# A change to a kernel

A Trainium2 kernel in raw Bass for eight cores. Each change is traced through the code before it is run; then its result is given, and at the end why.

## The inputs

From the reference program:

~~~python
D_MODEL = 1024
BATCH = 1
SEQ = 1024
DEPTH = 2
CHUNK = 64
HEAD_DIM = 64
A_HEADS = 8
A_LEFT_CHUNKS = 8
A_MAX_REL = 256
B_Q_HEADS = 8
B_KV_HEADS = 2
B_GROUP = B_Q_HEADS // B_KV_HEADS
B_WINDOW = 128
B_LEFT_CHUNKS = B_WINDOW // CHUNK - 1
ROPE_THETA = 10000.0
RMS_EPS = 1e-6
WIDTH_A = A_HEADS * HEAD_DIM
WIDTH_B = B_Q_HEADS * HEAD_DIM
KV_WIDTH_B = B_KV_HEADS * HEAD_DIM
SPLITS = (WIDTH_A, WIDTH_A, WIDTH_A, WIDTH_A, WIDTH_B, KV_WIDTH_B, KV_WIDTH_B, WIDTH_B, D_MODEL, D_MODEL)
D_IN = sum(SPLITS)
kernel_name = "hybrid_chunked_relbias_swa_sink_gated_merge"
_drawn_inputs = setup_inputs
def setup_inputs(seed: int = 0) -> dict:
    key = jax.random.key(seed)
    ks = jax.random.split(key, 10)
    x = jax.random.normal(ks[0], (BATCH, SEQ, D_MODEL), jnp.float32)
    offsets = jax.random.randint(ks[1], (BATCH,), 0, 100000, dtype=jnp.int32)
    positions = offsets[:, None] + jnp.arange(SEQ, dtype=jnp.int32)[None, :]
    norm_g = 1.0 + 0.05 * jax.random.normal(ks[2], (DEPTH, D_MODEL), jnp.float32)
    w_in = jax.random.normal(ks[3], (DEPTH, D_MODEL, D_IN), jnp.float32) * D_MODEL ** -0.5
    rel_bias = 0.5 * jax.random.normal(ks[4], (DEPTH, A_HEADS, 2 * A_MAX_REL + 1), jnp.float32)
    sinks = 0.5 * jax.random.normal(ks[5], (DEPTH, B_Q_HEADS), jnp.float32)
    w_a_out = jax.random.normal(ks[6], (DEPTH, WIDTH_A, D_MODEL), jnp.float32) * WIDTH_A ** -0.5
    w_b_out = jax.random.normal(ks[7], (DEPTH, WIDTH_B, D_MODEL), jnp.float32) * WIDTH_B ** -0.5
    w_out = jax.random.normal(ks[8], (DEPTH, D_MODEL, D_MODEL), jnp.float32) * D_MODEL ** -0.5
    final_g = 1.0 + 0.05 * jax.random.normal(ks[9], (D_MODEL,), jnp.float32)
    return {"x": x, "positions": positions, "norm_g": norm_g, "w_in": w_in,
            "rel_bias": rel_bias, "sinks": sinks, "w_a_out": w_a_out,
            "w_b_out": w_b_out, "w_out": w_out, "final_g": final_g}
def setup_inputs(seed=0):
    import zlib
    import numpy as np
    out = dict(_drawn_inputs(seed))
    spreads = {}
    factors = {'norm_g': 6.359, 'sinks': 8.0}
    for name, (base, spread) in spreads.items():
        noise = np.random.default_rng([zlib.crc32(name.encode()), seed]).standard_normal(out[name].shape)
        drawn = base * np.exp(spread * noise) if base else spread * noise
        out[name] = __import__('jax').numpy.asarray(drawn.astype(out[name].dtype))
    for name, factor in factors.items():
        out[name] = (out[name] * factor).astype(out[name].dtype)
    return out
~~~

## The kernel

This version passes the check below. Parts that the changes do not touch are left out, as marked.

~~~python
from collections import namedtuple
from contextlib import ExitStack
import concourse.bass as bass
import numpy as np
from concourse import mybir
F32 = mybir.dt.float32
F32R = mybir.dt.float32r
I32 = mybir.dt.int32
ACT = mybir.ActivationFunctionType
ALU = mybir.AluOpType
CORES = 8
P = 128
DEPTH = 2
# ... lines 14 to 16 left out
HD = 64
HEADS = 8
# ... lines 19 to 23 left out
HALF = HD // 2
# ... lines 25 to 29 left out
KC = D // P
ST = SEQ // P
# ... lines 32 to 38 left out
NA = 3
NB = 5 * P
HT = ([3, 4, 5, 6, 7, 0, 1, 2], [3, 4, 5, 6, 7])
HT0 = (0, len(HT[0]))
ROOTS = [(0, [3], 1), (0, [4], 2), (0, [5], 3), (0, [6, 7], 5), (0, [0, 1, 2], 8),
         (1, [3, 4, 5], 26), (1, [6, 7], 28), (2, [7], 32)]
ROOT1 = 5
SW = (LEFT["A"] + 1) * P
TW = 2 * A_MAX_REL + 1
EXT = SW + P - 1
TAB_STEPS = 17
# ... lines 50 to 53 left out
def plan_units():
    units = []
# ... lines 56 to 66 left out
OF_LAYER = [[t for t in UNITS if t.l == l] for l in range(DEPTH)]
# ... lines 68 to 74 left out
BLOCKS = [[("vA", 0), ("vA", 1), ("kA", 0), ("qA", 0), ("kA", 1), ("qA", 1), ("kA", 2), ("qA", 2), ("vA", 2), ("vA", 3),
# ... lines 76 to 82 left out
NW = len(BLOCKS[0])
W = {(l, *b): l * NW + i for l in range(DEPTH) for i, b in enumerate(BLOCKS[l])}
def block_id(n):
    kind, i = BLOCKS[n // NW][n % NW]
# ... lines 87 to 102 left out
PIECES, PN = [], {}
def add_piece(l, kind, a, b, blocks, tiles):
    PN[l, kind, a, b] = len(PIECES)
    PIECES.append(Piece(len(PIECES), l, kind, a, b, [W[(l, *x)] for x in blocks], tiles))
    return len(PIECES) - 1
def v_pieces(l, half, tiles):
    return [add_piece(l, "V", half, t, [("vA", 2 * half), ("vA", 2 * half + 1)], [t]) for t in tiles]
def k_pieces(l, p, parts=None):
    return [add_piece(l, "K", p, i, [("kA", p)], [None]) for i in parts or range(3 if l == 0 else 2)]
def q_pieces(p):
    return [add_piece(0, "Q", p, i, [("qA", p)], [None]) for i in range(2)]
def kv_pieces(l):
    return [add_piece(l, "KV", 0, a, [("kB", 0), ("vB", 0)], [a, a + 1]) for a in KBT[l][::2]]
def qb_pieces(l, half):
    tiles = ([3, 4], [5, 6], [7]) if l == 0 else ([7],)
    return [add_piece(l, "QB", half, i, [("qB", 2 * half), ("qB", 2 * half + 1)], ts) for i, ts in enumerate(tiles)]
def z_pieces(l):
    if l == 0:
        return [add_piece(0, "Z", b, i, [("zA", b) if b < 4 else ("zB", b - 4)], [None]) for b in range(8) for i in range(2)]
# ... lines 122 to 143 stand in the diff
V_FIRST[1] = [n for t in HT[1] for half in range(2) for n in v_pieces(1, half, [t])]
QA = [add_piece(1, "QA", half, 0, [("qA", 2 * half), ("qA", 2 * half + 1)], [7]) for half in range(2)]
spread(1, QA, -2, -2)
spread(1, k_pieces(1, 0), -1, -1)
spread(1, k_pieces(1, 1), 0, 0)
spread(1, kv_pieces(1), 1, 1)
spread(1, qb_pieces(1, 0), 2, 2)
spread(1, k_pieces(1, 2), 2, 2)
spread(1, k_pieces(1, 3), 3, 3)
spread(1, qb_pieces(1, 1), 4, 4)
Z2 = z_pieces(1)
G2 = [add_piece(1, "G2", br, c, [("gAgB"[2 * br:2 * br + 2], 2 * c), ("gAgB"[2 * br:2 * br + 2], 2 * c + 1)], [7])
      for br in range(2) for c in range(4)]
for i, n in enumerate(Z2 + G2):
    spread(1, [n], 5 + i, 5 + i)
STAGED = ("KV", "QB", "QA", "Z2")
STEP0 = (-2, -2)
LAG_T, LAG_V, LAG_Y = 2, 3, 4
# ... lines 162 to 164 left out
    for s, some in FILL[l].items():
# ... lines 166 to 168 left out
OUT_AT, latest = {}, [-99, -99]
for x in PIECES:
    if x.n in ENDS:
        latest[x.l] = OUT_AT[x.n] = max(latest[x.l], ENDS[x.n] + (x.kind in STAGED))
def rank(kinds):
    no, out = 0, {}
    for x in PIECES:
        if x.kind in kinds:
# ... lines 177 to 179 left out
OUT_NO = rank(("V", "K", "Q", "KV", "QB", "QA", "Z"))
STAGE_NO, ROPE_NO = rank(STAGED), rank(("KV", "QB"))
KV_NO, G2_NO, Z2_NO = rank(("KV",)), rank(("G2",)), rank(("Z2",))
def staged_at(l, s):
# ... lines 184 to 189 stand in the diff
        LAST_PIECE[n] = x.n
for l in range(DEPTH):
    for s in sorted(FILL[l], reverse=True):
        for n, c, _ in FILL[l][s]:
            if c == 0:
                for w in PIECES[n].blocks:
# ... lines 196 to 202 left out
BEFORE1 = W[1, "kA", 1]
for n in range(BEFORE1, LATE1):
    SPLIT_AT[1].setdefault(max(FIRST_USE[n] - 2, -2), []).append(n)
EARLY = 6
# ... lines 207 to 218 left out
O_UNITS = ([(c, t) for c in range(4) for t in ([3, 4, 5], [6, 7])], [(c, [7]) for c in range(4)])
# ... lines 220 to 227 left out
def build(nc, x, positions, norm_g, weights, rel_bias, sinks, final_g, rope_freq, pad, out):
    ctx = ExitStack()
    with ctx:
        base = (nc.sbuf_base + 1023) // 1024 * 1024 - 512
        def at(name, shape, dt, kb):
            return nc.alloc_sbuf_tensor_at(name, shape, dt, offset=base + int(kb * 1024))
        def sem(name):
            return ctx.enter_context(nc.semaphore(name))
        def wait(eng, s, value):
            if value > 0:
                eng.wait_ge(s, value)
        hTb = [at(f"hTb{i}", [P, KC, NB], F32R, 20 * i) for i in range(2)]
        hTa = [at(f"hTa{i}", [P, KC, NA * P], F32R, 40 + 12 * i) for i in range(2)]
# ... lines 241 to 250 left out
        ext = at("ext", [DEPTH * HEADS, EXT], F32, 141)
        norm_row = [at("norm_row0", [P, D], F32, 96), at("norm_row1", [P, D], F32, 182)]
        k_st = [[[at(f"k0{q}{u}", [P, SEQ], F32R, (128, 160)[q] + 4 * u) for u in range(2)] for q in range(2)],
                [[at(f"k1{q}{u}", [P, NB], F32R, 40 + 5 * q + 2.5 * u) for u in range(2)] for q in range(HP)]]
# ... lines 255 to 261 stand in the diff
        vb_st = [at("vb0", [P, 6, KV_HEADS, 3, HD], F32R, 52), at("vb1", [P, 2, KV_HEADS, 3, HD], F32R, 183.5)]
        pt = [at(f"pt{i}", [P, 5, 2, P], F32R, 102 + 5 * i) for i in range(2)]
        ptb = [at(f"ptb{i}", [P, 2, 2, 2, P], F32R, 102 + 5 * i) for i in range(2)]
# ... lines 265 to 272 stand in the diff
        yg = [[at("yg_hi", [P, KC, NB], F32R, 136), at("yg_lo", [P, KC, NB], F32R, 156)],
              None]
# ... lines 275 to 286 left out
        cos_t = at("cos_t", [P, ST, HALF], F32, 203)
        sin_t = at("sin_t", [P, ST, HALF], F32, 204)
# ... lines 289 to 300 left out
        ang = at("ang", [P, 2, ST * HALF], F32, 96)
# ... lines 302 to 304 left out
        acc = ctx.enter_context(nc.psum_tensor("acc", [P, 8, 512], F32))
        ext_dram = nc.dram_tensor("ext_dram", [DEPTH * HEADS, EXT + 1], F32, kind="Internal").ap()
# ... lines 307 to 314 left out
        (table_in, rope_in, sinks_in, norm_in, pad_in, gain_in, out_s, ext_ready, ext_out, ident_s, tab, tab_act, no_sq,
         masks_set, bias_set, hi_act, hi_pool, lo_pool, lo_dve, sq_done, ms_in, ms_done, rt_done, rs_done,
         xs_done, ht_ps, ht_hi, ht_lo, pj_done, pj_hi, pj_out, rope_m, rope_o, rt_ps, vb_hi, z2_tanh, z2_out, g2_out,
         qk_done, sk_done, mx_done, ex_done, ri_done, pr_done, tr_done, ph_done, pl_done, av_done, y_half, y_mid, y_done,
         zy_done, yg_h, yg_l, g_done, sig_done, yo_done, mm_done, mt_ps, mg_h, mg_l, o_done, x_new, fin_y) = [
             sem(n) for n in (
                 "table_in rope_in sinks_in norm_in pad_in gain_in out_s ext_ready ext_out ident_s tab tab_act no_sq "
                 "masks_set bias_set hi_act hi_pool lo_pool lo_dve sq_done ms_in ms_done rt_done rs_done "
                 "xs_done ht_ps ht_hi ht_lo pj_done pj_hi pj_out rope_m rope_o rt_ps vb_hi z2_tanh z2_out g2_out "
# ... lines 324 to 332 stand in the diff
            return sum(engine(a) == engine(n) for a in SPLIT_ORDER[:NTH[n] + 1])
        def hi_done(n):
# ... lines 335 to 349 left out
        def used(n):
# ... lines 351 to 353 left out
            kind, b = BLOCKS[l][i]
# ... lines 355 to 394 left out
                return y1[:, b, :]
            return ya[:, b, :] if b < HP else yb[:, b - HP, :]
# ... lines 397 to 403 stand in the diff
            if x.l == 1:
                return slice(320 * x.b, 320 * x.b + 320)
            return slice(0, NA * P) if x.b == 0 else slice(NA * P + 320 * (x.b - 1), NA * P + 320 * x.b)
# ... lines 407 to 427 left out
        def _(sp):
            x_v = x.rearrange("(m p) c -> p m c", p=P)
            def load(n):
                if FORMER[n] is not None:
                    sp.wait_ge(*used(FORMER[n]))
                elif n >= OUT1:
                    sp.wait_ge(av_done, OF_LAYER[1][FIRST_B[1]].g)
                elif n >= NW:
                    sp.wait_ge(o_done, len(O_UNITS[0]))
                    sp.wait_ge(ht_ps, HT0[1] + 2)
                elif n >= 18:
                    sp.wait_ge(av_done, OF_LAYER[0][FIRST_B[0]].g)
                s = slot(n)
                raw = w_raw[:, s] if s < SLOTS else wx_raw[:, s - SLOTS]
                sp.dma_start(raw, weights[n // NW, block_id(n)]).then_inc(w_in[slot(n)], 16)
            def load_x(l, t):
                sp.dma_start(x_tile(l, t), x_v[:, t, :]).then_inc((x_in, x_res)[l][t], 16)
            def load_bias(h):
                sp.wait_ge(bias_out[0 if h < BIAS_BUFS else 1 if h < HEADS else 2], 16)
                sp.dma_start(bias[h % BIAS_BUFS][:, :], bias_dram[h]).then_inc(bias_in[h % BIAS_BUFS], 16)
            def bias_rows(i, first, end):
                src = bass.AP(ext_dram.tensor, first * (EXT + 1) + P - 1, [[EXT + 1, end - first], [-1, P], [1, SW]])
                sp.dma_start(bias_dram[first:end], src).then_inc(bias_out[i], 16)
            load_x(0, HT[0][0])
            sp.dma_start(norm_row[0][:, :], norm_g[0:1].to_broadcast([P, D])).then_inc(norm_in, 16)
# ... lines 453 to 456 left out
            sp.dma_start(table[:, :], rel_bias.rearrange("l h r -> (l h) r")).then_inc(table_in, 16)
# ... lines 458 to 460 left out
            sp.dma_start(nsink, sinks.to_broadcast([P, DEPTH * HEADS])).then_inc(sinks_in, 16)
# ... lines 462 to 464 left out
            sp.dma_start(pad_f[:, :], pad.to_broadcast([P, SEQ])).then_inc(pad_in, 16)
            load_x(0, HT[0][7])
# ... lines 467 to 472 stand in the diff
                load(n)
            for h in range(BIAS_BUFS):
                load_bias(h)
            def steps(l):
                for s in range(STEP0[l], STEPS[l]):
                    for n in LOAD_AT[l].get(s, ()):
                        load(n)
                    if l == 0 and s == -1:
                        bias_rows(1, BIAS_BUFS, HEADS)
                    if l == 0 and s == 12:
                        bias_rows(2, HEADS, DEPTH * HEADS)
                    for h in range(l * HEADS + BIAS_BUFS, (l + 1) * HEADS):
                        former = last_of_head(h - BIAS_BUFS)
                        if former.i == s:
                            sp.wait_ge(mx_done, former.g + 1)
                            load_bias(h)
            steps(0)
            for n in range(LATE0, NW - 2):
                load(n)
                if n == LATE0 + 8:
                    sp.wait_ge(yg_l, 2 * HP)
                    sp.dma_start(norm_row[1][:, :], norm_g[1:2].to_broadcast([P, D])).then_inc(norm_in, 16)
            sp.wait_ge(yo_done, 2 * KC)
            for t in QT[0]:
                load_x(1, t)
            sp.wait_ge(mg_l, KC)
# ... lines 499 to 503 left out
            sp.wait_ge(qk_done, END[1])
            sp.dma_start(g_row[:, :], final_g.to_broadcast([P, D])).then_inc(gain_in, 16)
            for n in range(OUT1 + 4, 2 * NW):
                load(n)
            for half in range(2):
                sp.wait_ge(fin_y, half + 1)
                cols = slice(half * D // 2, (half + 1) * D // 2)
                sp.dma_start(out[:, cols], y_fin[:, cols]).then_inc(out_s, 16)
            sp.wait_ge(out_s, 32)
        @block.gpsimd
        def _(pool):
# ... lines 515 to 520 left out
            def split_hi(n):
                if hi_engine(n) == "pool":
                    raw, hi, _ = w_parts(n)
                    pool.wait_ge(*landed(n))
                    pool.tensor_scalar(hi, raw, 1.0, 1.0, ALU.mult, ALU.mult).then_inc(hi_pool, 1)
            def split_lo(n):
                if lo_engine(n) == "pool":
                    raw, hi, lo = w_parts(n)
                    pool.wait_ge(*hi_done(n))
                    pool.tensor_tensor(lo, raw, hi.bitcast(F32), ALU.subtract).then_inc(lo_pool, 1)
            def split(n):
                split_hi(n)
                split_lo(n)
            n_masks = [0]
            def step(ins):
# ... lines 536 to 547 left out
            def padding():
                pool.wait_ge(pad_in, 16)
                step(pool.tensor_scalar(pad_bc[:, :], pad_f[:, :], 1.0, 1.0, ALU.mult, ALU.mult))
                for i, m in enumerate(QT[0]):
                    step(pool.tensor_scalar(mask_b[0:CHUNK, i, CHUNK:P], pad_bc[0:CHUNK, m * P - CHUNK:m * P].bitcast(F32),
                                            1.0, 1.0, ALU.mult, ALU.mult))
                assert n_masks[0] == MASK_STEPS
# ... lines 555 to 565 left out
            def probs(t):
# ... lines 567 to 571 left out
                    return
                for u in range(2):
                    s = s_pair(t)[:, u, 0:2 * P]
# ... lines 575 to 588 stand in the diff
                    for t in units[FIRST_B[l]:]:
                        if t.i == s + 1:
                            sinks_of(t)
                    if l == 1:
                        for n in SPLIT_AT[l].get(s, ()):
                            split(n)
                    if 0 <= s < len(units):
                        probs(units[s])
# ... lines 597 to 599 left out
                    if l == 0:
                        for n in SPLIT_AT[l].get(s, ()):
                            split(n)
            steps(0)
# ... lines 604 to 611 left out
        def _(pe):
# ... lines 613 to 616 left out
            def h_transposes(l, i):
                pe.wait_ge(xs_done, HT0[l] + i + 1)
# ... lines 619 to 627 left out
            def bank_free(n):
# ... lines 629 to 633 left out
                elif m in OUT_NO:
                    pe.wait_ge(pj_out, OUT_NO[m])
# ... lines 636 to 639 left out
            def piece(n, first, end):
# ... lines 641 to 657 left out
                if end == KC * len(x.tiles):
                    mm.then_inc(pj_done, 1)
            def turn(n):
                x = PIECES[n]
                pe.wait_ge(rope_o, STAGE_NO[n])
                wide = P if x.kind == "KV" else 2 * P
                for cb in range(wide // P):
                    for j in range(len(x.tiles)):
                        mm = pe.transpose(turned(n)[:, cb, j * P:j * P + P],
                                          rc[x.l][:, j * wide + cb * P:j * wide + cb * P + P], ident[:, :])
                mm.then_inc(rt_ps, 1)
            def qk(t):
# ... lines 670 to 674 left out
                if t.which == "A":
                    if t.m == QT[t.l][0] and t.u == 0:
                        pe.wait_ge(pj_out, OUT_NO[PN[0, "Q", t.p, 1]] if t.l == 0 else
                                   max(OUT_NO[PN[1, "QA", t.p // 2, 0]], OUT_NO[PN[1, "K", t.p, 1]]))
                    wait(pe, mx_done, t.g)
# ... lines 680 to 695 left out
                if t.m == QT[t.l][0] and t.p % 2 == 0:
                    half = t.p // 2
                    last = PN[t.l, "QB", half, 2 if t.l == 0 else 0]
                    pe.wait_ge(pj_out, max(OUT_NO[last], OUT_NO[PN[t.l, "KV", 0, 6]]))
                wait(pe, mx_done, t.g if t.i == FIRST_B[t.l] else t.g - 1)
# ... lines 701 to 708 left out
            def tr(t):
                pe.wait_ge(pr_done, t.g + 1)
                for i, (first, k) in enumerate(parts_of(t)):
                    g = GROUP0[t.g] + i
                    wait(pe, pl_done, g - 1)
# ... lines 714 to 723 left out
            def av(t):
                pe.wait_ge(pl_done, GROUP0[t.g + 1])
                wait(pe, y_done, t.g)
                if t.which == "A":
                    pe.wait_ge(pj_out, max(OUT_NO[v_piece(t, m)] for m in t.keys))
# ... lines 729 to 739 left out
            def steps(l):
                units = OF_LAYER[l]
# ... lines 742 to 751 stand in the diff
                        av(units[s - LAG_V])
            def gates_and_branches():
                pe.wait_ge(mx_done, END[0])
                pe.wait_ge(pl_done, GROUP0[END[0]])
                pe.wait_ge(pj_out, max(v for n, v in OUT_NO.items() if PIECES[n].l == 0))
                for i in range(KC):
                    for br, name in enumerate(("gA", "gB")):
                        n = W[0, name, i]
                        pe.wait_ge(*split_done(n))
                        wait(pe, sig_done, 2 * (i - 1) + br + 1)
# ... lines 762 to 771 left out
                    for br in range(2):
                        wait(pe, mm_done, 3 * (i - 1) + br + 1)
# ... lines 774 to 818 left out
            pe.wait_ge(g2_out, len(G2))
# ... lines 820 to 856 left out
        def _(act):
            copy = ACT.Copy
            n_squares = [0]
            def squares(l, t, c0, cols, part):
                wait(act, sq_done, n_squares[0] - 1)
# ... lines 862 to 864 left out
            def root(i):
                l, tiles, _ = ROOTS[i]
# ... lines 867 to 869 left out
            def split_hi(n):
                if hi_engine(n) == "act":
                    raw, hi, _ = w_parts(n)
                    act.wait_ge(*landed(n))
                    act.activation(hi, raw, copy).then_inc(hi_act, 1)
# ... lines 875 to 878 left out
            def evac_hi(n):
                x, ps = PIECES[n], bank(n)
                if x.kind in STAGED:
                    act.wait_ge(rt_ps, STAGE_NO[n])
# ... lines 883 to 889 stand in the diff
                    src = ps[:, 0:256].rearrange("p (j u c) -> p j u c", j=2, u=2)
                    ins = act.activation(v_tile(x.l, x.a, x.tiles[0])[:, :, 0:4:3, :], src, copy)
                elif x.kind == "K":
# ... lines 893 to 897 left out
                elif x.kind == "Q":
                    if x.a == 0:
                        act.wait_ge(ext_out, 16)
# ... lines 901 to 924 left out
                else:
                    b, half = x.a, x.b
# ... lines 927 to 930 left out
                    ins = act.activation(z_act[b % 2][:, 320 * half:320 * half + 320], ps[:, 0:320], ACT.Tanh, scale=0.5)
                ins.then_inc(pj_hi, 1)
            def z2_out_of(n):
                f = PIECES[n].a
                act.wait_ge(rt_ps, STAGE_NO[n])
                act.activation(z_row[:, 2 * f:2 * f + 2, :], turned(n)[:, :, 0:P], copy, scale=0.5).then_inc(z2_out, 1)
            def g2_out_of(n):
                x = PIECES[n]
                act.wait_ge(pj_done, n + 1)
                act.activation(gate_row[x.a][:, 2 * x.b:2 * x.b + 2, :],
                               bank(n)[:, 0:256].rearrange("p (k s) -> p k s", k=2), ACT.Tanh, scale=0.5).then_inc(g2_out, 1)
# ... lines 942 to 948 stand in the diff
                elif x.kind == "Z2":
                    act.wait_ge(pj_done, n + 1)
                    act.wait_ge(rt_ps, STAGE_NO[n] - 1)
                    act.activation(rc[1][:, :], bank(n)[:, 0:256], ACT.Tanh, scale=0.5).then_inc(z2_tanh, 1)
# ... lines 953 to 964 left out
            def p_hi(t):
                wait(act, av_done, t.g - 1)
                for i, (first, k) in enumerate(parts_of(t)):
                    g = GROUP0[t.g] + i
                    act.wait_ge(tr_done, g + 1)
                    if t.which == "A":
                        dst, src = pt[t.g % 2][:, first:first + k, 0, :], tr_bank(g)[:, 0:k * P].rearrange("p (n c) -> p n c", c=P)
# ... lines 972 to 983 left out
            def steps(l):
                units = OF_LAYER[l]
# ... lines 986 to 1009 stand in the diff
                    act.wait_ge(x_in[HT[0][i]], 16)
# ... lines 1011 to 1025 stand in the diff
            for b in range(2 * HP):
                gated_hi(b)
            for i in range(KC):
                for br in range(2):
                    act.wait_ge(g_done, 2 * i + br + 1)
                    wait(act, mm_done, 3 * (i - 1) + (1 if br == 0 else 3))
# ... lines 1032 to 1035 left out
            for f, (c, tiles) in enumerate(O_UNITS[0]):
                act.wait_ge(x_new, f + 1)
                for t in tiles:
# ... lines 1039 to 1066 left out
        def _(dve):
# ... lines 1068 to 1070 left out
            def angle_step(i):
                if i == 0:
                    dve.wait_ge(rope_in, 32)
                    dve.wait_ge(xs_done, len(HT[0]))
                    ins = dve.tensor_copy(pos_f[:, :], pos_i[:, :])
                elif i == 1:
                    ins = dve.tensor_tensor(a0.rearrange("p (m c) -> p m c", m=ST),
                                            pos_f[:, :].unsqueeze(2).to_broadcast([P, ST, HALF]),
                                            freq[:, :].unsqueeze(1).to_broadcast([P, ST, HALF]), ALU.mult)
                elif i == 2:
                    ins = dve.tensor_scalar(tn, a0, 1 / (2 * np.pi), None, ALU.mult)
                elif i == 3:
                    ins = dve.tensor_copy(tn_i, tn)
                elif i == 4:
                    ins = dve.tensor_copy(tn, tn_i)
                elif i < 9:
                    ins = dve.scalar_tensor_tensor(out=a0, in0=tn, scalar=-PI2[i - 5], in1=a0, op0=ALU.mult, op1=ALU.add)
                elif i == 13:
                    ins = dve.tensor_scalar(a1, a0, np.pi / 2, None, ALU.add)
                elif i == 16:
                    ins = dve.tensor_scalar(ang[:, :, :], ang[:, :, :], 3.1415925, -3.1415925, ALU.min, ALU.max)
                else:
                    a = a1 if i > 13 else a0
                    limit, beyond = (-np.pi, ALU.is_lt) if i in (11, 12) else (np.pi, ALU.is_gt)
                    if i in (9, 11, 14):
                        ins = dve.tensor_scalar(wrap[:, :], a, limit, -2 * limit, beyond, ALU.mult)
                    else:
                        ins = dve.tensor_tensor(a, a, wrap[:, :], ALU.add)
                ins.then_inc(tab, 1)
            def bias_rows():
                dve.wait_ge(table_in, 16)
                far = SW - CHUNK * 2 + P - 1 - A_MAX_REL
                dve.tensor_scalar(ext[:, 0:far], table[:, TW - 1:TW].to_broadcast([DEPTH * HEADS, far]),
                                  1 / SCALE, None, ALU.mult).then_inc(ext_ready, 1)
                dve.tensor_scalar(ext[:, far:EXT], table[:, TW - 1:TW - 1 - (EXT - far):-1], 1 / SCALE, None,
                                  ALU.mult).then_inc(ext_ready, 1)
            def inverse_root(i):
                l, tiles, sq = ROOTS[i]
                at_ = slice(tiles[0], tiles[-1] + 1)
                ms, y, t = ssq[:, l, at_], rstd[:, l, at_], rsq[:, l, at_]
                dve.wait_ge(sq_done, sq)
# ... lines 1112 to 1123 left out
            def over_rms(l, i):
                t = HT[l][i]
                dst = xs7[:, :] if l == 1 and t == QT[1][0] else x_tile(l, t)
                dve.scalar_tensor_tensor(out=dst, in0=x_tile(l, t), scalar=rstd[:, l, t:t + 1], in1=norm_row[l][:, :],
                                         op0=ALU.mult, op1=ALU.mult).then_inc(xs_done, 1)
            def h_lo(l, i):
                hi, lo = h_rows(HT[l][i])
# ... lines 1131 to 1133 left out
            def split_lo(n):
                if lo_engine(n) == "dve":
                    raw, hi, lo = w_parts(n)
                    dve.wait_ge(*hi_done(n))
                    dve.tensor_tensor(lo, raw, hi.bitcast(F32), ALU.subtract).then_inc(lo_dve, 1)
            def evac_lo(n):
                x, ps = PIECES[n], bank(n)
                dve.wait_ge(pj_hi, OUT_NO[n])
                if x.kind == "V":
                    v = v_tile(x.l, x.a, x.tiles[0])
                    ins = dve.tensor_tensor(v[:, :, 1:3, :], ps[:, 0:256].rearrange("p (j u c) -> p j u c", j=2, u=2),
                                            v[:, :, 0:4:3, :].bitcast(F32), ALU.subtract)
                elif x.kind == "K":
                    cols = k_cols(x)
                    for u in range(2):
                        k = k_buffer(x)[u]
                        ins = dve.tensor_tensor(k[rows_of(1 - u), cols], ps[rows_of(u), 0:cols.stop - cols.start],
                                                k[rows_of(u), cols].bitcast(F32), ALU.subtract)
                elif x.kind == "Q":
                    cols = slice(320 * x.b, 320 * x.b + 320)
                    for u in range(2):
                        q, src = q_st[0][x.a % 2][u], ps[rows_of(u), 0:320]
                        hi = q[rows_of(u), 0, cols].bitcast(F32)
                        dve.tensor_tensor(q[rows_of(u), 1, cols], src, hi, ALU.subtract)
                        ins = dve.tensor_tensor(q[rows_of(1 - u), 0, cols], src, hi, ALU.subtract)
                elif x.kind == "KV":
                    w = len(x.tiles) * P
                    cols = slice((x.tiles[0] - KBT[x.l][0]) * P, (x.tiles[0] - KBT[x.l][0]) * P + w)
                    for u in range(2):
                        src, hi = ps[rows_of(u), 0:w], kb_st[x.l][rows_of(u), u, u, cols].bitcast(F32)
                        dve.tensor_tensor(kb_st[x.l][rows_of(u), u, 1 - u, cols], src, hi, ALU.subtract)
                        ins = dve.tensor_tensor(kb_st[x.l][rows_of(1 - u), u, u, cols], src, hi, ALU.subtract)
                elif x.kind == "QB":
                    w = len(x.tiles) * P
                    c0 = (x.tiles[0] - QT[x.l][0]) * P
                    for u in range(2):
                        q = qb_st[x.l][x.a]
                        ins = dve.tensor_tensor(q[rows_of(1 - u), u:4:2, c0:c0 + w], turned(n)[rows_of(u), :, 0:w],
                                                q[rows_of(u), u:4:2, c0:c0 + w].bitcast(F32), ALU.subtract)
                elif x.kind == "QA":
                    for u in range(2):
                        h, src = slice(4 * x.a + u, 4 * x.a + 4, 2), turned(n)[rows_of(u), :, 0:P]
                        hi = q1_st[rows_of(u), h, 0, :].bitcast(F32)
                        dve.tensor_tensor(q1_st[rows_of(u), h, 1, :], src, hi, ALU.subtract)
                        ins = dve.tensor_tensor(q1_st[rows_of(1 - u), h, 0, :], src, hi, ALU.subtract)
                else:
                    z = z_act[x.a % 2][:, 320 * x.b:320 * x.b + 320]
                    ins = dve.scalar_tensor_tensor(out=z, in0=z, scalar=1.0, in1=ps[:, 0:320], op0=ALU.add, op1=ALU.mult)
                ins.then_inc(pj_out, 1)
            def rope(n):
                x = PIECES[n]
                nt, wide, t0 = len(x.tiles), 4 if x.kind == "KV" else 8, x.tiles[0]
# ... lines 1186 to 1198 stand in the diff
                        dve.tensor_tensor(v[:, :, :, i, :], src, v[:, :, :, 1, :].bitcast(F32), ALU.subtract)
                dve.wait_ge(rope_m, 2 * ROPE_NO[n])
                c4, s4 = [v.rearrange("p (g t c) -> p g t c", t=2, c=HALF) for v in both]
                dve.tensor_tensor(c4[:, :, 0, :], c4[:, :, 0, :], s4[:, :, 1, :], ALU.subtract)
                dve.tensor_tensor(c4[:, :, 1, :], c4[:, :, 1, :], s4[:, :, 0, :], ALU.add).then_inc(rope_o, 1)
            def staged(n):
                x = PIECES[n]
                if x.kind in ("KV", "QB"):
                    rope(n)
                elif x.kind == "QA":
                    dve.wait_ge(pj_done, n + 1)
                    dve.wait_ge(rt_ps, STAGE_NO[n] - 1)
                    dve.tensor_copy(rc[1][:, :], bank(n)[:, 0:256]).then_inc(rope_o, 1)
                else:
                    dve.wait_ge(z2_tanh, Z2_NO[n])
                    dve.scalar_tensor_tensor(out=rc[1][:, :], in0=rc[1][:, :], scalar=1.0, in1=bank(n)[:, 0:256],
                                             op0=ALU.add, op1=ALU.mult).then_inc(rope_o, 1)
# ... lines 1216 to 1235 left out
            def recips(t):
                i = t.g % 8
                heads = slice(0, 1 if t.which == "A" else 2)
                dve.wait_ge(ex_done, t.g + 1)
                dve.reciprocal(rinv[:, i, heads], esum[:, i, heads]).then_inc(ri_done, 1)
            def p_lo(t):
                for i, (first, k) in enumerate(parts_of(t)):
                    g = GROUP0[t.g] + i
                    dve.wait_ge(ph_done, g + 1)
                    if t.which == "A":
                        hi, lo = [pt[t.g % 2][:, first:first + k, part, :] for part in range(2)]
                        src = tr_bank(g)[:, 0:k * P].rearrange("p (n c) -> p n c", c=P)
                    else:
                        hi, lo = [ptb[t.g % 2][:, :, part, :, :] for part in range(2)]
                        src = tr_bank(g).rearrange("p (j u c) -> p j u c", j=2, u=2)
                    dve.tensor_tensor(lo, src, hi.bitcast(F32), ALU.subtract).then_inc(pl_done, 1)
            def y_add(t, part):
                if part == 0:
                    dve.wait_ge(y_half, t.g + 1)
                else:
                    dve.wait_ge(y_mid, t.g + 1)
                for u in [t.u] if t.which == "A" else range(2):
                    c0 = (0 if t.which == "A" else 256 * u) + P * part
                    y = y_place(t, u)
                    ins = dve.tensor_tensor(y, acc[rows_of(u), 4, c0:c0 + P], y, ALU.add)
                ins.then_inc((y_mid, y_done)[part], 1)
            def gating(l, b):
                which, p = "AB"[b // HP], b % HP
                if l == 0:
                    dve.wait_ge(pj_out, OUT_NO[PN[0, "Z", b, 1]])
# ... lines 1266 to 1270 left out
            def gated_lo(b):
                hi, lo = [v[:, b, :] for v in yg[0]]
                dve.wait_ge(yg_h, b + 1)
                dve.scalar_tensor_tensor(out=lo, in0=y_block(0, b), scalar=0.5, in1=hi.bitcast(F32),
                                         op0=ALU.mult, op1=ALU.subtract).then_inc(yg_l, 1)
# ... lines 1276 to 1313 stand in the diff
            over_rms(0, 3)
            for i in range(2, len(HT[0])):
                h_lo(0, i)
                if i == 3:
                    inverse_root(4)
# ... lines 1319 to 1327 stand in the diff
                gated_lo(b)
            for i in range(KC):
                m = merged[i % 2][:, :]
                for br in range(2):
                    dve.wait_ge(sig_done, 2 * i + br + 1)
                    dve.wait_ge(yo_done, 2 * i + br + 1)
                    if br == 0:
                        wait(dve, mg_h, i - 1)
# ... lines 1336 to 1342 left out
            def residual(f):
                c, tiles = O_UNITS[0][f]
# ... lines 1345 to 1374 left out
            dve.wait_ge(g2_out, len(G2))
# ... lines 1376 to 1426 left out
~~~

## The check

Each version is built for the chip and then run in the instruction-level simulator with its race detector on. The run must end, and the outputs must be finite and agree with the reference within bounds. A version can fail by a data race, a semaphore race, a deadlock, NaN or inf, wrong values, a read of memory that it has not written, or a refusal by the build. The simulator fills memory that was never written with NaN and refuses most reads of bytes that still belong to an earlier tile.

## Change 1, to the kernel above

~~~diff
--- before.py
+++ after.py
@@ -122,22 +122,22 @@
     return [add_piece(1, "Z2", f, 0, [("zA", 2 * f), ("zA", 2 * f + 1)] if f < 2 else
                       [("zB", 2 * f - 4), ("zB", 2 * f - 3)], [7]) for f in range(4)]
 FILL = [{}, {}]
-def spread(l, pieces, first, last):
+def spread(l, pieces, first, last, ahead=0):
     chunks = [(n, c) for n in pieces for c in range(KC * len(PIECES[n].tiles))]
-    steps = last - first + 1
-    for s in range(steps):
-        some = chunks[len(chunks) * s // steps:len(chunks) * (s + 1) // steps]
+    steps, rest = last - first + 1, len(chunks) - ahead
+    for s in range(-1 if ahead else 0, steps):
+        some = chunks[:ahead] if s < 0 else chunks[ahead + rest * s // steps:ahead + rest * (s + 1) // steps]
         for n in sorted({n for n, _ in some}):
             of = [c for m, c in some if m == n]
             FILL[l].setdefault(first + s, []).append((n, of[0], of[-1] + 1))
 V_FIRST = [v_pieces(0, 0, HT[0]), None]
 spread(0, k_pieces(0, 0), -2, -2)
 spread(0, q_pieces(0), -1, -1)
-spread(0, k_pieces(0, 1) + q_pieces(1), 0, 9)
-spread(0, k_pieces(0, 2) + q_pieces(2), 10, 19)
-spread(0, v_pieces(0, 1, [0, 1, 2]), 20, 22)
-spread(0, v_pieces(0, 1, [3, 4]), 23, 23)
-spread(0, v_pieces(0, 1, [5, 6]) + k_pieces(0, 3, [0]) + v_pieces(0, 1, [7]) + k_pieces(0, 3, [1, 2]) + q_pieces(3), 24, 29)
+spread(0, k_pieces(0, 1) + q_pieces(1), 0, 8, KC - 1)
+spread(0, k_pieces(0, 2) + q_pieces(2), 10, 18)
+spread(0, v_pieces(0, 1, [0, 1, 2, 3]), 20, 22)
+spread(0, v_pieces(0, 1, [4, 5]) + k_pieces(0, 3, [0]) + v_pieces(0, 1, [6]) + k_pieces(0, 3, [1]) + v_pieces(0, 1, [7]) +
+       k_pieces(0, 3, [2]) + q_pieces(3), 23, 28)
 spread(0, kv_pieces(0) + qb_pieces(0, 0), 30, 37)
 spread(0, qb_pieces(0, 1), 40, 44)
 spread(0, z_pieces(0), 45, 61)
@@ -184,6 +184,9 @@
     return [x.n for x in PIECES if x.l == l and x.kind in STAGED and ENDS.get(x.n) == s]
 def out_at(l, s):
     return [x.n for x in PIECES if x.l == l and OUT_AT.get(x.n) == s]
+def lo_at(l, s):
+    return [x.n for x in PIECES if x.l == l and x.n in OUT_NO and x.n in OUT_AT and
+            OUT_AT[x.n] + (l == 0 and OUT_AT[x.n] >= 0) == s]
 FIRST_USE, LAST_PIECE = {}, {}
 for x in PIECES:
     for n in x.blocks:
@@ -255,7 +258,7 @@
         q_st = [[[at(f"q0{q}{u}", [P, 2, NB], F32R, (136, 168)[q] + 5 * u) for u in range(2)] for q in range(2)]]
         q1_st = at("q1_st", [P, HEADS, 2, P], F32R, 144)
         v_st = [at("v_st0", [P, ST, 2, 4, HD], F32R, 80), at("v_st1", [P, NB // P, HP, 4, HD], F32R, 156)]
-        v_late = at("v_late", [P, NA, 2, 4, HD], F32R, 96)
+        v_late = [at(f"v_late{i}", [P, 2, 4, HD], F32R, (96, 98, 100, 156)[i]) for i in range(NA + 1)]
         qb_st = [[at(f"qb0{i}", [P, 4, NB], F32R, (136, 160)[i]) for i in range(2)],
                  [at(f"qb1{i}", [P, 4, P], F32R, 60 + 2 * i) for i in range(2)]]
         kb_st = [at("kb0", [P, KV_HEADS, 2, 6 * P], F32R, 40), at("kb1", [P, KV_HEADS, 2, 2 * P], F32R, 96)]
@@ -265,8 +268,8 @@
         s_buf = [[at(f"s0{i}", [P, SW], F32, 146 + 2.5 * i) for i in range(4)],
                  [at(f"s1{i}", [P, SW], F32, 176 + 2.5 * i) for i in range(3)]]
         bias = [at(f"bias{i}", [P, SW], F32, 188 + 2.5 * i) for i in range(BIAS_BUFS)]
-        rc = [at("rc0", [P, 512], F32, 156), at("rc1", [P, 256], F32, 100)]
-        rs = [at("rs0", [P, 512], F32, 158), at("rs1", [P, 256], F32, 186.5)]
+        rc = [at("rc0", [P, 512], F32, 80), at("rc1", [P, 256], F32, 100)]
+        rs = [at("rs0", [P, 512], F32, 82), at("rs1", [P, 256], F32, 186.5)]
         ya = at("ya", [P, HP, NB], F32, 178)
         yb = at("yb", [P, HP, NB], F32, 88)
         z_act = [at(f"z_act{i}", [P, NB], F32, 170 + 2.5 * i) for i in range(2)]
@@ -324,9 +327,9 @@
                  "qk_done sk_done mx_done ex_done ri_done pr_done tr_done ph_done pl_done av_done y_half y_mid y_done "
                  "zy_done yg_h yg_l g_done sig_done yo_done mm_done mt_ps mg_h mg_l o_done x_new fin_y").split()]
         def hi_engine(n):
-            return "act" if n == 1 or (n >= BEFORE1 - 4 and n % 2) else "pool"
+            return "act" if n <= 1 or (n >= BEFORE1 - 4 and n % 2) else "pool"
         def lo_engine(n):
-            return "dve" if n == 1 or (n >= BEFORE1 - 4 and n % 2) else "pool"
+            return "dve" if n <= 1 or (n >= BEFORE1 - 4 and n % 2) else "pool"
         SPLIT_ORDER = list(range(BEFORE1)) + [n for s in sorted(SPLIT_AT[1]) for n in SPLIT_AT[1][s]]
         NTH = {n: i for i, n in enumerate(SPLIT_ORDER)}
         def so_far(engine, n):
@@ -397,7 +400,7 @@
         def v_tile(l, half, t):
             if l == 1:
                 return v_st[1][:, t - NA, 2 * half:2 * half + 2]
-            return v_late[:, t] if half == 1 and t < NA else v_st[0][:, t]
+            return v_late[t] if half == 1 and t <= NA else v_st[0][:, t]
         def v_piece(t, m):
             return PN[t.l, "V", t.p // 2, m]
         def k_cols(x):
@@ -467,6 +470,8 @@
             sp.dma_start(freq[:, :], rope_freq.to_broadcast([P, HALF])).then_inc(rope_in, 16)
             with nc.allow_non_contiguous_dma(reason="a few KB"):
                 sp.dma_start(pos_i[:, :], positions.rearrange("(m p) -> p m", p=P)).then_inc(rope_in, 16)
+            sp.wait_ge(ext_ready, 2)
+            sp.dma_start(ext_dram[:, 0:EXT], ext[:, :]).then_inc(ext_out, 16)
             sp.wait_ge(ext_out, 16)
             bias_rows(0, 0, BIAS_BUFS)
             for n in range(4, EARLY):
@@ -575,14 +580,14 @@
                     ins = pool.tensor_scalar(s, s, rinv[:, i, u:u + 1], 1.0, ALU.mult, ALU.mult)
                 ins.then_inc(pr_done, 1)
             masks()
-            split(0)
+            padding()
+            pool.wait_ge(xs_done, 6)
             split(2)
             split(3)
-            padding()
+            for n in range(4, EARLY):
+                split(n)
             for h in range(BIAS_BUFS):
                 corners(h)
-            for n in range(4, EARLY):
-                split(n)
             def steps(l):
                 units = OF_LAYER[l]
                 for s in range(STEP0[l], STEPS[l]):
@@ -742,10 +747,14 @@
                 for s in range(STEP0[l], STEPS[l]):
                     if 0 <= s < len(units):
                         qk(units[s])
-                    for n in staged_at(l, s - 1):
-                        turn(n)
+                    if l == 1:
+                        for n in staged_at(l, s - 1):
+                            turn(n)
                     for n, first, end in FILL[l].get(s, ()):
                         piece(n, first, end)
+                    if l == 0:
+                        for n in staged_at(l, s - 1):
+                            turn(n)
                     if 0 <= s - LAG_T < len(units):
                         tr(units[s - LAG_T])
                     if 0 <= s - LAG_V < len(units):
@@ -883,7 +892,7 @@
                 else:
                     act.wait_ge(pj_done, n + 1)
                 if x.kind == "V":
-                    if x.l == 0 and x.a == 1 and x.tiles[0] < NA:
+                    if x.l == 0 and x.a == 1 and x.tiles[0] <= NA:
                         act.wait_ge(tab_act, 2)
                     elif x.l == 0 and x.a == 1:
                         act.wait_ge(av_done, last_of_pair(0, "A", 1).g + 1)
@@ -942,7 +951,7 @@
             def staged_hi(n):
                 x = PIECES[n]
                 if x.kind == "KV":
-                    act.wait_ge(rope_m, 2 * ROPE_NO[n])
+                    act.wait_ge(pj_done, n + 1)
                     t0 = x.tiles[0] - KBT[x.l][0]
                     src = bank(n).rearrange("p (m i c) -> p m i c", m=2, c=HD)[:, :, 2:4, :]
                     act.activation(vb_st[x.l][:, t0:t0 + 2, :, 1, :], src, copy).then_inc(vb_hi, 1)
@@ -986,24 +995,26 @@
                 for s in range(STEP0[l], STEPS[l]):
                     if 0 <= s < len(units):
                         exps(units[s])
-                    for n in out_at(l, s):
-                        {"Z2": z2_out_of, "G2": g2_out_of}.get(PIECES[n].kind, evac_hi)(n)
-                    for n in staged_at(l, s):
-                        staged_hi(n)
+                    if l == 1:
+                        for n in out_at(l, s):
+                            {"Z2": z2_out_of, "G2": g2_out_of}.get(PIECES[n].kind, evac_hi)(n)
+                        for n in staged_at(l, s):
+                            staged_hi(n)
                     if 0 <= s - LAG_T < len(units):
                         p_hi(units[s - LAG_T])
                     if 0 <= s - LAG_V < len(units):
                         y_out(units[s - LAG_V])
-                    if l == 0 and s == TAB_STEPS:
-                        act.wait_ge(tab, TAB_STEPS)
-                        act.activation(sin_t[:, :, :].rearrange("p m c -> p (m c)"), ang[:, 0, :], ACT.Sin).then_inc(tab_act, 1)
-                        act.activation(cos_t[:, :, :].rearrange("p m c -> p (m c)"), ang[:, 1, :], ACT.Sin).then_inc(tab_act, 1)
+                    if l == 0:
+                        for n in out_at(l, s):
+                            evac_hi(n)
+                        for n in staged_at(l, s):
+                            staged_hi(n)
                     for n in SPLIT_AT[l].get(s, ()):
                         split_hi(n)
             act.wait_ge(no_sq, 1)
             act.activation(warm[:, 1:2], warm[:, 0:1], ACT.Sqrt)
-            for step, i in (("sq", 0), ("root", 0), ("w", 1), ("hi", 0), ("sq", 1), ("root", 1), ("sq", 2), ("root", 2),
-                            ("ext", 0), ("hi", 1), ("v", 0), ("sq", 3), ("sq", 4), ("root", 3), ("hi", 2), ("sq", 5),
+            for step, i in (("sq", 0), ("root", 0), ("w", 0), ("w", 1), ("hi", 0), ("sq", 1), ("root", 1), ("sq", 2),
+                            ("root", 2), ("hi", 1), ("v", 0), ("sq", 3), ("sq", 4), ("root", 3), ("hi", 2), ("sq", 5),
                             ("v", 1), ("sq", 6), ("hi", 3), ("sq", 7), ("root", 4), ("v", 2), ("hi", 4), ("v", 3),
                             ("hi", 5), ("v", 4), ("hi", 6), ("v", 5), ("hi", 7), ("v", 6), ("v", 7)):
                 if step == "sq":
@@ -1011,15 +1022,15 @@
                     squares(0, HT[0][i], 0, D, 0)
                 elif step == "root":
                     root(i)
-                elif step == "ext":
-                    act.wait_ge(ext_ready, 2)
-                    act.dma_start(ext_dram[:, 0:EXT], ext[:, :]).then_inc(ext_out, 16)
                 elif step == "w":
                     split_hi(i)
                 elif step == "hi":
                     h_hi(0, i)
                 else:
                     evac_hi(V_FIRST[0][i])
+            act.wait_ge(tab, TAB_STEPS)
+            act.activation(sin_t[:, :, :].rearrange("p m c -> p (m c)"), ang[:, 0, :], ACT.Sin).then_inc(tab_act, 1)
+            act.activation(cos_t[:, :, :].rearrange("p m c -> p (m c)"), ang[:, 1, :], ACT.Sin).then_inc(tab_act, 1)
             act.activation(warm[:, 1:2], warm[:, 0:1], ACT.Exp)
             steps(0)
             act.wait_ge(y_done, END[0])
@@ -1186,13 +1197,14 @@
                 ps = bank(n).rearrange("p (m g c) -> p m g c", m=2, c=HALF)[:, 0:nt, 0:wide, :]
                 dve.wait_ge(pj_done, n + 1)
                 wait(dve, rt_ps, STAGE_NO[n] - 1)
+                if x.kind == "KV":
+                    dve.wait_ge(vb_hi, KV_NO[n])
                 both = [v[x.l][:, 0:nt * wide * HALF] for v in (rc, rs)]
                 for dst, tb in zip(both, (cos_t, sin_t)):
                     dve.tensor_tensor(dst.rearrange("p (m g c) -> p m g c", m=nt, c=HALF), ps,
                                       tb[:, t0:t0 + nt, :].unsqueeze(2).to_broadcast([P, nt, wide, HALF]),
                                       ALU.mult).then_inc(rope_m, 1)
                 if x.kind == "KV":
-                    dve.wait_ge(vb_hi, KV_NO[n])
                     v = vb_st[x.l][:, t0 - KBT[x.l][0]:t0 - KBT[x.l][0] + 2]
                     src = bank(n).rearrange("p (m i c) -> p m i c", m=2, c=HD)[:, :, 2:4, :]
                     for i in (0, 2):
@@ -1276,38 +1288,34 @@
             def steps(l):
                 units = OF_LAYER[l]
                 for s in range(STEP0[l], STEPS[l]):
+                    if 0 <= s - LAG_Y < len(units):
+                        y_add(units[s - LAG_Y], 0)
+                        y_add(units[s - LAG_Y], 1)
                     if 0 <= s < len(units):
                         maxes(units[s])
-                    old = 0 <= s - LAG_Y < len(units)
-                    if old:
-                        y_add(units[s - LAG_Y], 0)
-                    if 0 <= s < len(units):
+                        if l == 1:
+                            recips(units[s])
+                    for n in lo_at(l, s):
+                        evac_lo(n)
+                    for n in staged_at(l, s - (l == 0)):
+                        staged(n)
+                    if l == 0 and 0 <= s < len(units):
                         recips(units[s])
-                    if old:
-                        y_add(units[s - LAG_Y], 1)
-                    for n in out_at(l, s):
-                        if n in OUT_NO:
-                            evac_lo(n)
-                    for n in staged_at(l, s):
-                        staged(n)
                     if 0 <= s - LAG_T < len(units):
                         p_lo(units[s - LAG_T])
                     for b in GATE_AT[l].get(s, ()):
                         gating(l, b)
-                    if l == 0 and 0 <= s < TAB_STEPS:
-                        wait(dve, tab, s)
-                        angle_step(s)
                     for n in SPLIT_AT[l].get(s, ()):
                         split_lo(n)
             inverse_root(0)
             dve.wait_ge(norm_in, 16)
             over_rms(0, 0)
+            split_lo(0)
             split_lo(1)
             h_lo(0, 0)
             for i in (1, 2):
                 inverse_root(i)
                 over_rms(0, i)
-            bias_rows()
             h_lo(0, 1)
             evac_lo(V_FIRST[0][0])
             inverse_root(3)
@@ -1319,9 +1327,14 @@
                 evac_lo(V_FIRST[0][i - 1])
                 if i + 2 < len(HT[0]):
                     over_rms(0, i + 2)
+                if i == 5:
+                    bias_rows()
             evac_lo(V_FIRST[0][-1])
             dve.wait_ge(sinks_in, 16)
             dve.tensor_scalar(nsink, nsink, -1.0, None, ALU.mult)
+            for i in range(TAB_STEPS):
+                wait(dve, tab, i)
+                angle_step(i)
             steps(0)
             dve.wait_ge(zy_done, 2 * HP)
             for b in range(2 * HP):
~~~

### Trace

1. Hunks in order.
- `spread` gains `ahead`; layer 0 fills for K/Q/V move, mostly one step earlier.
- `lo_at`: layer 0 `evac_lo` moves one step after `OUT_AT` when that is ≥ 0.
- `v_late` becomes four 2 KiB tiles at 96, 98, 100, 156.
- `rc0`/`rs0` move from 156/158 to 80/82.
- Split of weight 0 goes to ACT and DVE; `v_tile` sends tile 3 of half 1 to `v_late[3]`.
- The `ext_dram` store moves from ACT to SP.
- Pool: padding first, then `xs_done` 6, splits, corners.
- PE: layer 0 `turn` after `piece`. ACT: layer 0 evacuations after `y_out`; KV `staged_hi` waits `pj_done`; Sin before `steps(0)`.
- DVE: `vb_hi` wait earlier, reordered steps, `bias_rows` at i == 5, angle steps before `steps(0)`.

2. `spread(0, K1+Q1, 0, 8, KC-1)`: 40 chunks. Seven are emitted at step -1, and 33 over nine steps: 3, 4, 4 and so on, last end at step 8. K1 block 0 keeps its final chunk for step 0. With `ahead=0` the loop begins at 0 and `some` is the old formula. All chunks are emitted once.

3. Can PE `qk(10)` wait on a `pj_out` that DVE gives too late? Last Q1 ends at 8, `lo_at` puts it at DVE step 9, after `maxes(9)`. `qk(10)` needs only step 9. Pair 2: end 18, lo 19, unit 20. Pair 3: nine pieces, 72 chunks over 23 to 28, lo 29, unit 30. QB half 0: end 37, `OUT_AT` 38, lo 39, unit 40. QB half 1: end 44, out 45, lo 46, before unit 50. None waits on a later DVE step.

4. V half 1. Tiles 0..3: 32 chunks over 20 to 22 (10, 11, 11); tile 3 ends 22, lo 23. `av(units[20])` is at PE step 23, behind `qk(23)`, so DVE can pass `maxes(23)` and reach lo. Tile 4 ends 23, tile 5 24, tile 6 (chunks 24-31) 25, tile 7 (40-47) 26. If units run all tiles of a head first, `av` needs tile 7 at PE step 27, and lo is DVE step 27. Tight, but enough. The other unit order is looser.

5. PSUM bank reuse. `bank_free` and `bank` bodies are left out. KV+QB is 88 chunks, 11 per step: KV0 ends 31 (lo 33), KV1 ends 32 (lo 34), KV2 starts 32, QB0 starts 34, QB1 starts 35, QB2 starts 37, KV2 lo is 36. KV `evac_lo` reads `ps = bank(n)` after the turn, so the bank stays held until lo. With two banks KV2 would need KV0's lo from step 33 and deadlock. Is it two? A `qk` waits `mx_done, t.g`, so scores are single buffered over two banks (640 columns); B fits one bank per unit; `tr` waits `pl_done, g - 1`, two banks; y is bank 4. That leaves three of eight. With three, QB0 at 34 needs KV0 (33), QB1 at 35 needs KV1 (34), QB2 at 37 needs KV2 (36). This layout is an inference from printed waits.

6. `turn` after `piece` at PE step 38: it waits `rope_o`, made by DVE `staged_at(l, s - 1)` at step 38, after `maxes(38)`. QB1 and QB2 both end at 37; the second rope waits the first turn, which PE issues in the same step without further need. ACT `evac_hi` at 38 waits `rt_ps`; its `exps(38)` and `p_hi(36)` come first. But `p_hi(36)` needs `tr(36)`, after the turns on PE, and the turns need only DVE ropes, which precede `recips` and `p_lo`. DVE `lo_at(38)` needs ACT step 37 at most. No cycle.

7. KV bank: ACT now reads `bank(n)` after `pj_done`, and DVE's rope would read the same bank. The Trainium skill's PSUM page says two engines reading one bank collide. `dve.wait_ge(vb_hi, KV_NO[n])` now stands before the first rope read, which orders them. ACT writes `vb0` at 52 over `hTa`, whose last reader is KV0 (tile 2), covered by `pj_done`.

8. `rc0`/`rs0` at 80..84 cover `v_st0` tiles 0 and 1. Last reader is `av` of unit 17. The first rope is DVE step 32, after `y_add(units[28], 0)` waited `y_half` behind a later `av`. Half 1 uses tiles 4..7 there, 88..96. `yb` begins at 88. Weight slots beyond `SLOTS` load after `av_done` reaches the `g` of layer 1's first B unit (all units before it), and where `wx_raw` lies is left out; an overlap with 80..84 cannot be read off.

9. `v_late[3]` at 156..158: `s03` ends at 156, `k01` begins at 160, and `rc0` left. ACT waits `tab_act, 2`, needed for `ang` at 96. Its last reader is at PE step 42; `yg_lo` comes later through `y_done`.

10. Startup. `hi_engine(0)` is act, `lo_engine(0)` dve; both engines perform 0 then 1, matching `SPLIT_ORDER`; Pool drops it. `ext`: DVE at i == 5 has no need of `ext_out`; SP then stores, and ACT's Q evacuation waits `ext_out`. The SP loads before that point have no printed dependence on Q0. Pool's `xs_done` 6 needs DVE i == 3, which rests on weights 0 and 1 only. `load(4)` precedes the bias loads, so splitting 4 and 5 before corners closes.

11. Angle steps wait `xs_done` 8 before touching `norm_row0`'s bytes, and each waits `tab, i`. ACT waits `tab` 17 and DVE does not wait for ACT meanwhile.

12. DVE `gating(0, b)` waits its own `pj_out` for Z. `GATE_AT` is left out; if it named `OUT_AT` itself, the later `evac_lo` would hang the queue. Last Z ends 61, lo 62; with 60 units and `LAG_Y` 4 the loop plausibly reaches 63. The printed lines do not show a gate before its lo.

13. Other DVE reorders: `y_add(s-4)` needs ACT `y_out` of step s-1, and PE `av(s-3)` follows `qk(s)`, so moving it first is harmless. `recips` after `staged` in layer 0 only delays `ri_done`.

14. Weighing: no printed line gives a certain fault. The riskiest access is the moved rope scratch over `v_st0`, closed by DVE's `y_add` waits before step 32. The unseen `GATE_AT` and extra slot places leave doubt, a hang being the likeliest failure. The forecast is a pass.

Verdict before the run: it passes the check (chance of passing: 66 in 100).

### Result

The version passed the check. It also gave the right result on a Trainium2 chip.

## Why change 1 passed

A near version failed with a data race:

~~~text
PsumBankConflict: PSUM bank conflict (core 0): DVE READ(acc) and the earlier Activation READ(acc) both use PSUM bank 5, partitions 0-31, and nothing orders them: the earlier instruction is Activation instruction #215 and engine DVE is only synchronized with Activation instructions through #214.
Prior Instruction I-7816 : ACT Activation wait:S[pj_done]>=37 out=[dt.float32r@vb0_98_set+64:[[2304, 128], [192, 4], [1, 64]]] in=[dt.float32@acc_set+2688:[[4096, 128], [256, 2], [1, 128]], 0, 1, 0] func=ActivationFunctionType.Copy  update:S[vb_hi]++1
[cut]
~~~

From that version to this one:

~~~diff
--- before.py
+++ after.py
@@ -1198,4 +1198,6 @@
                 dve.wait_ge(pj_done, n + 1)
                 wait(dve, rt_ps, STAGE_NO[n] - 1)
+                if x.kind == "KV":
+                    dve.wait_ge(vb_hi, KV_NO[n])
                 both = [v[x.l][:, 0:nt * wide * HALF] for v in (rc, rs)]
                 for dst, tb in zip(both, (cos_t, sin_t)):
@@ -1204,5 +1206,4 @@
                                       ALU.mult).then_inc(rope_m, 1)
                 if x.kind == "KV":
-                    dve.wait_ge(vb_hi, KV_NO[n])
                     v = vb_st[x.l][:, t0 - KBT[x.l][0]:t0 - KBT[x.l][0] + 2]
                     src = bank(n).rearrange("p (m i c) -> p m i c", m=2, c=HD)[:, :, 2:4, :]
~~~

The riskiest move is in `staged_hi`. The ACT copy out of a KV bank used to wait for `rope_m`, so it ran after DVE's two multiplies. It now waits only for `act.wait_ge(pj_done, n + 1)`, which is also all that DVE's rope needs for the bank. Both engines read that one bank. `dve.wait_ge(vb_hi, KV_NO[n])`, now before the multiplies, puts all of DVE's reads after the ACT copy.

The near version kept that wait below the multiplies, beside the subtractions. Its message shows the ACT copy waiting for `S[pj_done]>=37`, writing `vb0_98_set` and updating `vb_hi`. DVE's read of bank 5 was ordered only through Activation instruction #214, while the copy is #215. The DVE instruction is cut off; it is likely the first rope multiply. Counting pieces in creation order puts KV0 at n = 36, so 37 is its `n + 1`.

The deciding rule comes from the message and from the Trainium skill's PSUM page: two engines on one bank and quadrant must be ordered, even when both only read. By that page the near version risks `PSUM_COLLISION` and wrong reads on a chip (not run). The full version ran correctly on one.

The trace in hindsight. The forecast was right. Step 7 decided it: it named the shared bank and the line `dve.wait_ge(vb_hi, KV_NO[n])` that the near version lacks at that place. The final weighing, though, called the rope scratch over `v_st0` the riskiest access, while the fault next door was the bank order of step 7.

Recounted and holding: 33 chunks over nine steps, 88 chunks at 11 per step, KV lo at 33, 34 and 36, and `xs_done` 6 at i == 3.

Step 5 inferred three projection banks; bank 5 in the message fits that. Steps 5, 8 and 12 rested on left-out lines (`bank_free`, the place of `wx_raw`, `GATE_AT`). The pass settles that no hang or detected overlap arises from them.

To carry over. When a change loosens a wait on one engine so that it no longer runs after another engine's reads of a PSUM bank, check that the other engine now waits before its first access to that bank, reads included, and not merely before it uses the first engine's output.
